# A change to a kernel

A Trainium2 kernel in Tile. Each change is traced through the code before it is run; then its result is given, and at the end why.

## The inputs

From the reference program:

~~~python
D_MODEL = 2048
BATCH = 1
SEQ = 256
DEPTH = 2
N_MIXERS = 2
N_MLSTM = (DEPTH + 1) // 2
N_FOX = DEPTH // 2
MLSTM_HEADS = 4
MLSTM_DQK = D_MODEL // (2 * MLSTM_HEADS)
MLSTM_DV = D_MODEL // MLSTM_HEADS
MLSTM_QK = MLSTM_HEADS * MLSTM_DQK
MLSTM_V = MLSTM_HEADS * MLSTM_DV
MLSTM_IN = 2 * MLSTM_QK + 2 * MLSTM_V + 2 * MLSTM_HEADS
MLSTM_CHUNK = 64
GATE_SOFTCAP = 15.0
FOX_HEAD_DIM = 128
FOX_HEADS = D_MODEL // FOX_HEAD_DIM
FOX_IN = 3 * D_MODEL + FOX_HEADS
Q_BLOCK = 128
FFN_MULT = 256
D_FF = ((8 * D_MODEL + 3 * FFN_MULT - 1) // (3 * FFN_MULT)) * FFN_MULT
EPS = 1e-6
kernel_name = "hybrid_mlstm_fox_adaln_trunk"
_drawn_inputs = setup_inputs
def setup_inputs(seed: int = 0) -> dict:
    key = jax.random.key(seed)
    ks = jax.random.split(key, 20)
    f32 = jnp.float32
    nrm = lambda k, shape, s: jax.random.normal(k, shape, f32) * s
    x = nrm(ks[0], (BATCH, SEQ, D_MODEL), 1.0)
    c = nrm(ks[1], (BATCH, D_MODEL), 1.0)
    ada_w = nrm(ks[2], (DEPTH, D_MODEL, 6 * D_MODEL), 0.5 * D_MODEL ** -0.5)
    ada_b = nrm(ks[3], (DEPTH, 6 * D_MODEL), 0.02)
    norm_mix_w = 1.0 + nrm(ks[4], (DEPTH, D_MODEL), 0.05)
    norm_ffn_w = 1.0 + nrm(ks[5], (DEPTH, D_MODEL), 0.05)
    mlstm_w_in = nrm(ks[6], (N_MLSTM, D_MODEL, MLSTM_IN), D_MODEL ** -0.5)
    b_i = nrm(ks[7], (N_MLSTM, MLSTM_HEADS), 0.1)
    b_f = jnp.linspace(3.0, 6.0, MLSTM_HEADS, dtype=f32)[None, :] + nrm(ks[8], (N_MLSTM, MLSTM_HEADS), 0.1)
    mlstm_b_gates = jnp.concatenate([b_i, b_f], axis=-1)
    mlstm_norm_w = 1.0 + nrm(ks[9], (N_MLSTM, MLSTM_V), 0.05)
    mlstm_w_out = nrm(ks[10], (N_MLSTM, MLSTM_V, D_MODEL), MLSTM_V ** -0.5)
    fox_w_in = nrm(ks[11], (N_FOX, D_MODEL, FOX_IN), D_MODEL ** -0.5)
    fox_b_f = 4.0 + nrm(ks[12], (N_FOX, FOX_HEADS), 0.5)
    fox_w_out = nrm(ks[13], (N_FOX, D_MODEL, D_MODEL), D_MODEL ** -0.5)
    ffn_w_gate_up = nrm(ks[14], (DEPTH, D_MODEL, 2 * D_FF), D_MODEL ** -0.5)
    ffn_w_down = nrm(ks[15], (DEPTH, D_FF, D_MODEL), D_FF ** -0.5)
    final_norm_w = 1.0 + nrm(ks[16], (D_MODEL,), 0.05)
    return {"x": x, "c": c, "ada_w": ada_w, "ada_b": ada_b,
            "norm_mix_w": norm_mix_w, "norm_ffn_w": norm_ffn_w,
            "mlstm_w_in": mlstm_w_in, "mlstm_b_gates": mlstm_b_gates,
            "mlstm_norm_w": mlstm_norm_w, "mlstm_w_out": mlstm_w_out,
            "fox_w_in": fox_w_in, "fox_b_f": fox_b_f, "fox_w_out": fox_w_out,
            "ffn_w_gate_up": ffn_w_gate_up, "ffn_w_down": ffn_w_down,
            "final_norm_w": final_norm_w}
def setup_inputs(seed=0):
    import zlib
    import numpy as np
    out = dict(_drawn_inputs(seed))
    spreads = {}
    factors = {'norm_mix_w': 3.048, 'mlstm_norm_w': 6.476, 'fox_b_f': 82.288}
    for name, (base, spread) in spreads.items():
        noise = np.random.default_rng([zlib.crc32(name.encode()), seed]).standard_normal(out[name].shape)
        drawn = base * np.exp(spread * noise) if base else spread * noise
        out[name] = __import__('jax').numpy.asarray(drawn.astype(out[name].dtype))
    for name, factor in factors.items():
        out[name] = (out[name] * factor).astype(out[name].dtype)
    return out
~~~

## The kernel

This version passes the check below. Parts that the changes do not touch are left out, as marked.

~~~python
from contextlib import ExitStack
from itertools import chain
import concourse.bass as bass
import concourse.tile as tile
from concourse import mybir
from concourse._compat import with_exitstack
from concourse.masks import make_identity
F32 = mybir.dt.float32
F32R = mybir.dt.float32r
BF16 = mybir.dt.bfloat16
AF = mybir.ActivationFunctionType
ALU = mybir.AluOpType
AX = mybir.AxisListType
ET = mybir.EngineType
P = 128
T = 256
D = 2048
KT = D // P
DFF = 5632
EPS = 1e-6
X_CUTS = ((0, 4), (4, 8), (8, 12), (12, 15), (15, 16))
NEG = -1e30
QN = (6, 9)
CFG = dict(first=4, pace=(1.0, 1.0, 1.0), n2=4, lr=(0.9, 0.9, 0.95, 1.0, 1.15), sr=0.95, nsplit=11,
    r0=(0.75, 0.7, 0.8, 0.5), fr=0.66, r1=(0.3, 0.3, 0.3, 0.3))
@with_exitstack
def kernel_body(
    ctx: ExitStack,
    tc: tile.TileContext,
    x, c, ada_w, params, w_in, w_gates, b_gates, w_out,
    fox_in, fox_gates, fox_b, fox_out, gate_up, down, final_norm_w, out,
):
    nc = tc.nc
    const = ctx.enter_context(tc.tile_pool(name="const", bufs=1))
    slots = ctx.enter_context(tc.tile_pool(name="slots", bufs=16))
    rawp = ctx.enter_context(tc.tile_pool(name="rawp", bufs=5))
    splitp = ctx.enter_context(tc.tile_pool(name="splitp", bufs=4))
    tmp = ctx.enter_context(tc.tile_pool(name="tmp", bufs=4))
    att = ctx.enter_context(tc.tile_pool(name="att", bufs=1))
    psum = ctx.enter_context(tc.tile_pool(name="psum", bufs=6, space=bass.MemoryType.PSUM))
    aux = ctx.enter_context(tc.tile_pool(name="aux", bufs=2, space=bass.MemoryType.PSUM))
    dram = ctx.enter_context(tc.tile_pool(name="dram", bufs=4, space=bass.MemoryType.DRAM))
    n_name = [0]
    def nm(s):
        n_name[0] += 1
        return f"{s}_{n_name[0]}"
    def slot(dt=F32):
        return slots.tile([P, 1024], dt, tag="slot", name=nm("slot"))
    def bank():
        return psum.tile([P, 512], F32, tag="mm", name=nm("mm"))
    def abank():
        return aux.tile([P, 512], F32, tag="aux", name=nm("aux"))
    def t512():
        return tmp.tile([P, 512], F32, tag="t512", name=nm("t512"))
    def t256():
        return t512()[:, :T]
    def small(shape, tag, dt=F32, bufs=2):
        return att.tile(shape, dt, tag=tag, name=nm(tag), bufs=bufs)
    ident = const.tile([P, P], F32, name="ident")
    make_identity(nc, ident)
    identb = const.tile([P, P], BF16, name="identb")
    make_identity(nc, identb)
    ones = const.tile([P, P], F32, name="ones")
    nc.gpsimd.memset(ones, 1.0)
    eps_t = const.tile([P, 1], F32, name="eps_t")
    nc.gpsimd.memset(eps_t, EPS)
    sel = const.tile([96, 16], BF16, name="sel")
    nc.gpsimd.memset(sel, 0.0)
# ... lines 69 to 73 left out
    mask = const.tile([P, P], BF16, name="mask")
    nc.gpsimd.memset(mask, 0.0)
    nc.gpsimd.affine_select(
        out=mask, in_=mask, pattern=[[-1, P]], compare_op=ALU.is_ge,
        fill=NEG, base=0, channel_multiplier=1,
    )
    crow = slot()[:1, :]
    crow2 = slot()[:1, :]
    nc.scalar.dma_start(crow, c[:, :1024])
    nc.scalar.dma_start(crow2, c[:, 1024:])
    prm = const.tile([P, 272], F32, name="prm")
    bg_m = const.tile([64, 1], F32, name="bg_m")
    nc.vector.memset(bg_m, 0.0)
    nc.gpsimd.dma_start(bg_m[0:4, :], b_gates[0, 0:4][:, None])
    nc.gpsimd.dma_start(bg_m[32:36, :], b_gates[0, 4:8][:, None])
    bg_f = const.tile([16, 1], F32, name="bg_f")
    nc.gpsimd.dma_start(bg_f, fox_b[0][:, None])
    mods = [const.tile([P, 96], F32, name=f"mods{i}") for i in range(2)]
    acc = [const.tile([P, 96], F32, name=f"acc{i}") for i in range(2)]
    g_raw = const.tile([P, KT, 8], F32, name="g_raw")
    junk0 = const.tile([P, 1], F32, name="junk0")
    R = const.tile([P, T], F32, name="R")
    X = const.tile([P, 2, D], F32, name="X")
    xs = [slot().rearrange("p (k t) -> p k t", t=T) for _ in range(4)]
    xT = [xs[k // 4][:, k % 4, :] for k in range(KT)]
    hT = const.tile([P, KT, 2 * T], F32R, name="hT")
    start_order = ctx.enter_context(ExitStack())
    start_order.enter_context(tc.manual_schedule(engines={ET.PE, ET.DVE, ET.Activation, ET.SP}))
    for i, (k0, k1) in enumerate(X_CUTS):
        nc.sync.dma_start(xs[k0 // 4][:, k0 % 4 : (k1 - 1) % 4 + 1, :], x[:, k0:k1, :])
        if i == 1:
            nc.sync.dma_start(prm, params)
    nc.gpsimd.dma_start(g_raw, w_gates)
    cs = const.tile([P, D], F32, name="cs")
    nc.vector.memset(junk0, 0.0)
    nc.scalar.activation(junk0, junk0, AF.Silu)
    cps = []
    for i, row in enumerate((crow, crow2)):
        for j in range(2):
            ps = bank()
            nc.tensor.matmul(
                ps, ones[:1, :P], row[:, 512 * j : 512 * (j + 1)], start=True, stop=True
            )
            cps.append(ps)
    def squares(i, eng):
        k0, k1 = X_CUTS[i]
        src = xs[k0 // 4][:, k0 % 4 : (k1 - 1) % 4 + 1, :].rearrange("p k t -> p (k t)")
        s = slot()[:, : (k1 - k0) * T]
        if eng is nc.scalar:
            nc.scalar.square(s, src)
        else:
            nc.vector.tensor_tensor(s, src, src, op=ALU.mult)
        return s
    def cond(i):
        nc.scalar.activation(cs[:, 512 * i : 512 * (i + 1)], cps[i], AF.Silu)
    sq = squares(0, nc.vector)
    s1 = squares(1, nc.scalar)
    cond(0)
    nc.vector.tensor_tensor(sq, sq, s1, op=ALU.add)
    s2 = squares(2, nc.scalar)
    cond(1)
    nc.vector.tensor_tensor(sq, sq, s2, op=ALU.add)
    s3 = squares(3, nc.scalar)
    s_end = squares(4, nc.scalar)
    cond(2)
    nc.vector.tensor_tensor(sq[:, : 3 * T], sq[:, : 3 * T], s3, op=ALU.add)
    cond(3)
    nw_mix = [prm[:, 0:16], prm[:, 16:32]]
    nw_ffn = [prm[:, 32:48], prm[:, 48:64]]
    nw_hs = prm[:, 64:80]
    adb = [prm[:, 80:176], prm[:, 176:272]]
    SH1, SC1, G1, SH2, SC2, G2 = range(6)
    for layer in range(2):
        for vec, nw in ((SC1, nw_mix), (SC2, nw_ffn)):
            b = adb[layer][:, 16 * vec : 16 * vec + 16]
            nc.vector.scalar_tensor_tensor(
                out=b, in0=b, scalar=1.0, in1=nw[layer], op0=ALU.add, op1=ALU.mult
            )
    def set_mods(layer, vec, k0, n):
        j = slice(16 * vec + k0, 16 * vec + k0 + n)
        m, a, b = mods[layer][:, j], acc[layer][:, j], adb[layer][:, j]
        if vec in (SC1, SC2):
            nw = (nw_mix if vec == SC1 else nw_ffn)[layer][:, k0 : k0 + n]
            if n == 1:
                nc.vector.scalar_tensor_tensor(
                    out=m, in0=a, scalar=nw, in1=b, op0=ALU.mult, op1=ALU.add
                )
                return
            nc.vector.tensor_tensor(m, a, nw, op=ALU.mult)
            a = m
        nc.vector.tensor_tensor(m, a, b, op=ALU.add)
    def ada_tile(layer, vec, k):
        j = 16 * vec + k
        raw = rawp.tile([P, D], F32, tag="raw", name=nm("ada"))
        nc.sync.dma_start(raw, ada_w[layer, j])
        nc.vector.scalar_tensor_tensor(
            out=raw, in0=raw, scalar=1.0, in1=cs, op0=ALU.mult, op1=ALU.mult,
            accum_out=acc[layer][:, j : j + 1],
        )
    background = []
    credit = [0.0]
    done = set()
    def want(layer, *vecs, halves=(0, 1)):
        for q in (q for h in halves for q in (2 * h, 2 * h + 1)):
            for v in vecs:
                background.extend((layer, v, k) for k in range(4 * q, 4 * q + 4))
    pending = []
    def grow_all():
        while pending:
            grow(*pending.pop(0))
    def bg(n):
        credit[0] += n
        while credit[0] >= 1.0 and background:
            credit[0] -= 1.0
            layer, v, k = background.pop(0)
            ada_tile(layer, v, k)
            if k % 4 == 3:
                set_mods(layer, v, k - 3, 4)
                done.add((layer, v, k // 4))
                if v in (G1, G2) and all((layer, v, q) in done for q in range(4)):
                    pending.append((layer, v))
        credit[0] = min(credit[0], 1.0)
    def need(layer, v, q):
        while (layer, v, q) not in done:
            assert background
            bg(1.0)
    steps = []
    later = []
    def settle(n=0):
        while len(later) > n:
            later.pop(0)()
    def drain(n=None):
        if steps:
            settle()
        for _ in range(len(steps) if n is None else min(n, len(steps))):
            steps.pop(0)()
    def tick(n, adv=1):
        drain(adv)
        grow_all()
        bg(n)
    def fetch(w, k0, nk, c0):
        raw = rawp.tile([P, nk, 512], F32, tag="raw", name=nm("raw"))
        nc.sync.dma_start(raw, w[c0 // 512, k0 // 4, :, k0 % 4 : k0 % 4 + nk, :])
        return raw
    def split(raw, j, aside=False):
        if aside:
            hi, lo = (slot(F32R).rearrange("p (k c) -> p k c", c=512) for _ in range(2))
        else:
            hi = splitp.tile([P, 2, 512], F32R, tag="hi", name=nm("hi"))
            lo = splitp.tile([P, 2, 512], F32R, tag="lo", name=nm("lo"))
        nc.scalar.copy(hi, raw[:, j : j + 2, :])
        nc.vector.tensor_tensor(lo, raw[:, j : j + 2, :], hi.bitcast(F32), op=ALU.subtract)
        return [(hi[:, i, :], lo[:, i, :]) for i in range(2)]
    def load_w(w, k0, nk, c0):
        raw = fetch(w, k0, nk, c0)
        return [p for j in range(0, nk, 2) for p in split(raw, j)]
    def mm_b(ps, hi, lo, rhs, first, last):
        def big():
            nc.tensor.matmul(ps, hi, rhs, start=first, stop=last, skip_group_check=True)
        def little():
            nc.tensor.matmul(
                ps[:, T:], lo, rhs[:, :T], start=False, stop=False, skip_group_check=True
            )
        if last:
# ... lines 238 to 242 left out
    def mm_t(ps, hi, lo, act, t, first, last):
        a = act[:, t * P : (t + 1) * P]
        b = act[:, T + t * P : T + (t + 1) * P]
        nc.tensor.matmul(ps, a, hi, start=first, stop=False, skip_group_check=True)
        nc.tensor.matmul(ps, a, lo, start=False, stop=False, skip_group_check=True)
        nc.tensor.matmul(ps, b, hi, start=False, stop=last, skip_group_check=True)
    def mm_a(ps, hi, lo, act, first, last):
        for t in range(2):
            mm_t(ps[t], hi, lo, act, t, first, last)
    def group_b(w, nk, c0, act, evac, bgn, adv=1):
        banks = [bank() for _ in range(4)]
        for k in range(0, nk, 4):
            ws = load_w(w, k, 4, c0)
            for m in range(4):
                cols = slice(m * P, (m + 1) * P)
                for j, (hi, lo) in enumerate(ws):
                    mm_b(
                        banks[m], hi[:, cols], lo[:, cols], act(k + j), k + j == 0, k + j == nk - 1
# ... lines 261 to 265 left out
    def flush():
        while late:
            late.pop(0)()
    def group_a(
        w, c0, act, bgn, adv=1, ka=0, kb=KT, row0=0, seed=None, banks=None, before=None, each=None
    ):
        begun = banks is not None or seed is not None
        if banks is None:
            banks = [bank() for _ in range(2)]
        if seed is not None:
            for t in range(2):
                nc.scalar.copy(banks[t], seed[:, t, :])
        for k in range(ka, kb, 4):
            if before:
                before(k)
            ws = load_w(w, row0 + k, 4, c0)
            flush()
            if each:
                each(k)
            for j, (hi, lo) in enumerate(ws):
                mm_a(banks, hi, lo, act(k + j), not begun and k + j == ka, k + j == kb - 1)
            tick(bgn, adv)
        return banks
    def copy_a(dst, banks):
        for t in range(2):
            nc.scalar.copy(dst[:, t, :], banks[t])
    def turned(src, i):
        ps = abank()
        for j in range(2):
            for t in range(2):
                nc.tensor.transpose(
                    ps[:, j * T + t * P : j * T + (t + 1) * P],
                    src[:, t, (2 * i + j) * P : (2 * i + j + 1) * P], ident,
                )
        return ps.rearrange("p (k t) -> p k t", t=T)
    def total(ps, out, scale=None):
        b = t256()
        nc.scalar.activation(b, ps[:, T:], AF.Copy, scale=1.0 if scale is None else scale)
        if scale is None:
            nc.vector.tensor_tensor(out, ps[:, :T], b, op=ALU.add)
        else:
            nc.vector.scalar_tensor_tensor(
                out=out, in0=ps[:, :T], scalar=scale, in1=b, op0=ALU.mult, op1=ALU.add
            )
    def split_act(src, dst):
        nc.scalar.copy(dst[:, :T], src)
        nc.vector.tensor_tensor(dst[:, T:], src, dst[:, :T].bitcast(F32), op=ALU.subtract)
    def rstd_from(ss, scale):
        r = small([P, 2], "rstd")[:, : ss.shape[1]]
        nc.scalar.activation(r, ss, AF.Sqrt, bias=eps_t, scale=scale)
        nc.vector.reciprocal(r, r)
        return r
    def ready_sqrt(src):
        junk = small([P, 1], "warm")
        nc.scalar.square(junk, src)
        nc.scalar.activation(junk, junk, AF.Sqrt)
    def norm_tile(k, layer, sc, sh):
        a = mods[layer][:, 16 * sc + k : 16 * sc + k + 1]
        b = mods[layer][:, 16 * sh + k : 16 * sh + k + 1]
        t1 = t256()
        nc.vector.scalar_tensor_tensor(
            out=t1, in0=xT[k], scalar=a, in1=R, op0=ALU.mult, op1=ALU.mult
        )
        dst = hT[:, k, :]
        nc.scalar.activation(dst[:, :T], t1, AF.Identity, bias=b)
        nc.vector.scalar_tensor_tensor(
            out=dst[:, T:], in0=t1, scalar=b, in1=dst[:, :T].bitcast(F32),
            op0=ALU.add, op1=ALU.subtract,
        )
    def h_act(k):
        return hT[:, k, :]
    rows = {}
    def grow(layer, vec):
        ps = abank()
        cols = mods[layer][:, 16 * vec : 16 * vec + 16]
        nc.tensor.transpose(ps[:16, :P], cols, ident)
        g = t512()[:16, :P]
        nc.scalar.copy(g, ps[:16, :P])
        flat = dram.tile([16, P], F32, tag="row", name=nm("row"))
        nc.gpsimd.dma_start(flat, g)
        if (layer, vec) == (1, G2):
            dst = [cs]
        else:
            dst = [slot() for _ in range(2)]
        src = flat.rearrange("a b -> (a b)")
        n = D // len(dst)
        for i, d in enumerate(dst):
            nc.gpsimd.dma_start(d, src[n * i : n * (i + 1)][None, :].to_broadcast([P, n]))
        rows[layer, vec] = [
            d[:, 512 * i : 512 * (i + 1)] for d in dst for i in range(n // 512)
        ]
    class Residual:
        def __init__(self, layer, g, last):
            for q in range(4):
                need(layer, g, q)
            grow_all()
            self.G, self.last = rows[layer, g], last
            if last:
                self.ss = small([P, 2, 4], "ss")
        def __call__(self, i, t, ps, squared=True):
            m = t512()
            cols = X[:, t, 512 * i : 512 * (i + 1)]
            nc.vector.tensor_tensor(m, ps, self.G[i], op=ALU.mult)
            nc.vector.tensor_tensor(cols, cols, m, op=ALU.add)
            if self.last and squared:
                self.square(i, t)
        def square(self, i, t):
            nc.scalar.activation(
                t512(), X[:, t, 512 * i : 512 * (i + 1)], AF.Square,
                accum_out=self.ss[:, t, i : i + 1],
            )
        def both(self, i, banks):
            for t in range(2):
                self(i, t, banks[t])
        def before_last(self):
            part = small([P, 2], "part")
            nc.vector.tensor_reduce(
                out=part, in_=self.ss[:, :, 0:3], axis=AX.X, op=ALU.add
            )
            self.bias = small([P, 2], "sbias")
            nc.vector.tensor_scalar(self.bias, part, 1.0 / D, EPS, op0=ALU.mult, op1=ALU.add)
        def rstd(self, t):
            r = small([P, 1], "rstd1")
            nc.scalar.activation(
                r, self.ss[:, t, 3:4], AF.Sqrt, bias=self.bias[:, t : t + 1], scale=1.0 / D
            )
            nc.vector.reciprocal(r, r)
            return r
    class Norm:
        def __init__(self, res, layer, sc, sh):
            self.res, self.layer, self.sc, self.sh = res, layer, sc, sh
            self.r, self.x, self.ps, self.f = {}, {}, {}, {}
        def rstd(self, t):
            self.r[t] = self.res.rstd(t)
        def scale(self, t, q, eng=None):
            if q % 2 == 0:
                self.x[t, q // 2] = slot()
            dst = self.x[t, q // 2][:, 512 * (q % 2) : 512 * (q % 2) + 512]
            src = X[:, t, 512 * q : 512 * (q + 1)]
            if q % 2 == 0:
                nc.vector.tensor_scalar(dst, src, self.r[t], None, op0=ALU.mult)
            else:
                nc.scalar.activation(dst, src, AF.Copy, scale=self.r[t])
        def turn(self, t, q, n=1):
            src = self.x[t, q // 2][:, 512 * (q % 2) : 512 * (q % 2) + 512]
            self.ps[t, q] = []
            for _ in range(n):
                ps = abank()
                for j in range(4):
                    cols = slice(j * P, (j + 1) * P)
                    nc.tensor.transpose(ps[:, cols], src[:, cols], ident)
                self.ps[t, q].append(ps)
        def one(self, dst, ps, q, j, eng):
            k = 4 * q + j
            m = mods[self.layer]
            a = m[:, 16 * self.sc + k : 16 * self.sc + k + 1]
            b = m[:, 16 * self.sh + k : 16 * self.sh + k + 1]
            src = ps[:, j * P : (j + 1) * P]
            if eng is nc.scalar:
                nc.scalar.activation(dst, src, AF.Identity, scale=a, bias=b)
            else:
                nc.vector.tensor_scalar(dst, src, a, b, op0=ALU.mult, op1=ALU.add)
        def high(self, t, q):
            need(self.layer, self.sc, q)
            need(self.layer, self.sh, q)
            self.f[t, q] = f = t512().rearrange("p (k t) -> p k t", t=P)
            for j in range(4):
                self.one(hT[:, 4 * q + j, t * P : (t + 1) * P], self.ps[t, q][0], q, j, nc.scalar)
                self.one(f[:, j, :], self.ps[t, q][1], q, j, nc.vector)
        def low(self, t, q):
            hi = hT[:, 4 * q : 4 * q + 4, t * P : (t + 1) * P]
            lo = hT[:, 4 * q : 4 * q + 4, T + t * P : T + (t + 1) * P]
            nc.vector.tensor_tensor(lo, self.f[t, q], hi.bitcast(F32), op=ALU.subtract)
        def affine(self, t, q):
            need(self.layer, self.sc, q)
            need(self.layer, self.sh, q)
            self.f[t, q] = f = t512().rearrange("p (k t) -> p k t", t=P)
            for j in range(4):
                self.one(
                    f[:, j, :], self.ps[t, q][0], q, j, nc.scalar if q % 2 == 0 else nc.vector
                )
            nc.scalar.copy(hT[:, 4 * q : 4 * q + 4, t * P : (t + 1) * P], f)
            self.low(t, q)
        def rest(self, t, q):
            self.turn(t, q)
            self.affine(t, q)
    def bridge(w, row0, nk, c0, act, res, i, norm, w2, heads, rate=0.0):
        tb = [bank() for _ in range(2)]
        for k in range(0, nk - 8, 4):
# ... lines 455 to 465 left out
        def last(t, *js):
            for j in js:
                mm_t(tb[t], *tail[j], act(nk - 8 + j), t, False, j == 7)
        hb = {c: [bank() for _ in range(2)] for c in heads[:2]}
        def begin(t, n):
            ps = hb[heads[n]][t]
            for j, (hi, lo) in enumerate(head[n]):
                a = h_act(j)[:, t * P : (t + 1) * P]
                nc.tensor.matmul(ps, a, hi, start=j == 0, stop=False, skip_group_check=True)
                nc.tensor.matmul(ps, a, lo, start=False, stop=False, skip_group_check=True)
            for j, (hi, lo) in enumerate(head[n]):
                b = h_act(j)[:, T + t * P : T + (t + 1) * P]
                nc.tensor.matmul(ps, b, hi, start=False, stop=False, skip_group_check=True)
# ... lines 479 to 511 left out
    def carry_on(w2, hb, norm, rate):
        todo = [(0, 2), (1, 2), (0, 3), (1, 3)]
        def each(k):
            if todo:
                norm.rest(*todo.pop(0))
            if todo:
                norm.scale(*todo[0])
        for k in (4, 8):
            for n, (c, banks) in enumerate(hb.items()):
                group_a(w2, c, h_act, rate, ka=k, kb=k + 4, banks=banks, each=each if n < 2 else None)
    def scratch(n):
        tiles = []
        def get():
            if not tiles:
                sl = slot()
                tiles.extend(sl[:n, T * i : T * (i + 1)] for i in range(4))
            return tiles.pop(0)
        return get
    def log_sigmoid(xv, new):
        e, u = new(), new()
        nc.scalar.activation(e, xv, AF.Abs)
        nc.scalar.activation(e, e, AF.Exp, scale=-1.0)
        nc.vector.tensor_scalar(u, e, 1.0, None, op0=ALU.add)
        nc.vector.scalar_tensor_tensor(
            out=e, in0=u, scalar=-1.0, in1=e, op0=ALU.add, op1=ALU.subtract
        )
        nc.scalar.activation(u, u, AF.Ln)
# ... lines 539 to 543 left out
    def split3(u, n, new):
        u3 = att.tile([96, T], BF16, tag="u3", name=nm("u3"), bufs=1)
# ... lines 546 to 549 left out
        nc.vector.tensor_copy(p, u)
        nc.scalar.copy(u3[0:n, :], p)
        nc.vector.tensor_tensor(r, u, p, op=ALU.subtract)
        nc.vector.tensor_copy(p2, r)
        nc.scalar.copy(u3[32 : 32 + n, :], p2)
        nc.vector.tensor_tensor(r, r, p2, op=ALU.subtract)
        nc.scalar.copy(u3[64 : 64 + n, :], r)
        return u3
    def gate_weights(raw, pieces):
        ws = []
        for k in range(0, KT, 8):
            g = slot(F32R).rearrange("p (k c) -> p k c", c=P)
            nc.gpsimd.memset(g.bitcast(F32), 0.0)
            s = 0
            for at, m in pieces:
                src = raw[:, k : k + 8, s : s + m]
                hi = g[:, :, at : at + m]
                nc.scalar.copy(hi, src)
                nc.vector.tensor_tensor(
                    g[:, :, 64 + at : 64 + at + m], src, hi.bitcast(F32), op=ALU.subtract
                )
                s += m
            for j in range(8):
                ws.append(g[:, j, :])
        return ws
    def gate_rows(gw, n, new):
        ps = bank()
        for k in range(KT):
            nc.tensor.matmul(ps, gw[k], h_act(k), start=k == 0, stop=k == KT - 1)
        g = new()[:n, :]
        b = new()[:n, :]
        nc.scalar.copy(b, ps[64 : 64 + n, :T])
        nc.vector.tensor_tensor(b, ps[:n, T:], b, op=ALU.add)
        nc.vector.tensor_tensor(g, ps[:n, :T], b, op=ALU.add)
        return g
    causal = ((0, P), (T, 2 * T))
    def logits(u3, h, ps, stop):
        nc.tensor.matmul(
            ps.rearrange("p (t s) -> p t s", t=2), sel[:, h : h + 1].to_broadcast([96, P]),
            u3[:, None, :].to_broadcast([96, 2, T]),
            start=True, stop=False, skip_group_check=True,
        )
        nc.tensor.matmul(
            ps.rearrange("p (b s) -> p b s", b=4)[:, 0::3, :], identb,
            mask[:, None, :].to_broadcast([P, 2, P]),
            start=False, stop=stop, skip_group_check=True,
        )
    packed = ((0, P), (P, 3 * P))
    def x_block(t, j):
        ps = abank()
        for i in range(4):
            nc.tensor.transpose(
                ps[:, i * P : (i + 1) * P], xT[4 * j + i][:, t * P : (t + 1) * P], ident
            )
        nc.scalar.copy(X[:, t, 512 * j : 512 * (j + 1)], ps)
    ready_sqrt(eps_t)
    x_block(0, 0)
    ssb = bank()
    parts = [sq[:, T * i : T * (i + 1)] for i in range(4)] + [s_end]
    for t in range(2):
        for i, src in enumerate(parts):
            nc.tensor.matmul(
                ssb[:, t : t + 1], src[:, t * P : (t + 1) * P], ones[:, :1],
                start=i == 0, stop=i == len(parts) - 1,
            )
    r0 = small([P, 2], "rstd")
    nc.scalar.activation(r0, ssb[:, :2], AF.Sqrt, bias=eps_t, scale=1.0 / D)
    x_block(1, 0)
    def row_scale():
        nc.vector.reciprocal(r0, r0)
        dg = t256().rearrange("p (t c) -> p t c", t=2)
        nc.vector.tensor_tensor(
            dg, ident[:, None, :].to_broadcast([P, 2, P]), r0[:, :, None].to_broadcast([P, 2, P]),
            op=ALU.mult,
        )
        ps = bank()
        nc.tensor.matmul(ps[:, :T], ones, dg, start=True, stop=True)
        nc.scalar.copy(R, ps[:, :T])
        for t in range(2):
            x_block(t, 1)
    w = w_in
    COLS = [2048 + 512 * i for i in range(8)] + [0, 1024, 512, 1536]
    SP = [None] * 12
    FIRST, N2 = CFG["first"], CFG["n2"]
    full = {}
    def norm_full(k):
        a = mods[0][:, 16 * SC1 + k : 16 * SC1 + k + 1]
        b = mods[0][:, 16 * SH1 + k : 16 * SH1 + k + 1]
        t1 = t256()
        nc.vector.scalar_tensor_tensor(
            out=t1, in0=xT[k], scalar=a, in1=R, op0=ALU.mult, op1=ALU.mult
        )
        full[k] = f = t256()
        nc.scalar.activation(f, t1, AF.Identity, bias=b)
        split_act(f, hT[:, k, :])
    def early():
        for k in range(KT):
            for vec in (SC1, SH1):
                ada_tile(0, vec, k)
                if k == 0 and vec == SC1:
                    row_scale()
                set_mods(0, vec, k, 1)
                if vec == SC1:
                    yield
            if k < 4:
                norm_full(k)
            else:
                norm_tile(k, 0, SC1, SH1)
            at[0] = k + 1
            yield
    at = [0]
    gen = early()
    def upto(k):
        while at[0] < k:
            next(gen)
    owe = [0.0]
    def pace(n):
        owe[0] += n
        while owe[0] >= 1.0:
            owe[0] -= 1.0
            next(gen, None)
    vbanks = [[bank(), bank()] if i < 3 else [abank(), abank()] for i in range(FIRST)]
    for k in range(4):
        upto(k + 1)
        for i in range(0, FIRST, 2):
            raw = slot()
            for h in range(2):
                nc.sync.dma_start(
                    raw[:, 512 * h : 512 * (h + 1)], w[COLS[i + h] // 512, 0, :, k, :]
                )
            for h in range(2):
                for t in range(2):
                    nc.tensor.matmul(
                        vbanks[i + h][t], full[k][:, t * P : (t + 1) * P],
                        raw[:, 512 * h : 512 * (h + 1)], start=k == 0, stop=k == 3,
                    )
    start_order.close()
    for t in range(2):
        for j in (2, 3):
            steps.append(lambda t=t, j=j: x_block(t, j))
    def keep(i, banks, func=AF.Copy):
        if SP[i] is None:
            SP[i] = slot().rearrange("p (t c) -> p t c", t=2)
        for t in range(2):
            nc.scalar.activation(SP[i][:, t, :], banks[t], func)
    for i in range(FIRST):
        later.append(lambda i=i: keep(i, vbanks[i]))
    def unit(i, ka, kb, rate, func=AF.Copy, adv=1):
        if len(later) > 2:
            settle(2)
        banks = [bank() for _ in range(2)]
        seeded = SP[i] is not None
        if seeded:
            for t in range(2):
                nc.scalar.copy(banks[t], SP[i][:, t, :])
        for k in range(ka, kb, 4):
            upto(k + 4)
            ws = load_w(w, k, 4, COLS[i])
            settle(1)
            for j, (hi, lo) in enumerate(ws):
                mm_a(banks, hi, lo, h_act(k + j), not seeded and k + j == ka, k + j == kb - 1)
            if at[0] < KT:
                if ka == 4:
                    drain(1)
                pace(rate)
            else:
                tick(rate, adv)
        later.append(lambda: keep(i, banks, func))
    PACE = CFG["pace"]
    settle(2)
    for i in range(FIRST, 12):
        unit(i, 0, 4, PACE[0])
    for i in range(12):
        unit(i, 4, 8, PACE[1])
    for i in range(N2):
        unit(i, 8, 12, PACE[2])
    upto(KT)
    start = [12 if i < N2 else 8 for i in range(12)]
    LR = CFG["lr"]
    want(0, G1)
    want(0, SC2, SH2, halves=(0,))
    gw = gate_weights(g_raw, [(0, 4), (32, 4)])
    unit(0, start[0], KT, LR[0])
    new64, new = scratch(64), scratch(4)
    g = gate_rows(gw, 64, new64)
    nc.scalar.activation(g, g, AF.Identity, bias=bg_m)
    nc.scalar.activation(g, g, AF.Tanh, scale=1.0 / 15.0)
    li = new()
    nc.vector.tensor_scalar(li, g[0:4, :], 15.0, None, op0=ALU.mult)
    fp = new()
    nc.scalar.activation(fp, g[32:36, :], AF.Copy, scale=15.0)
    lf = log_sigmoid(fp, new)
    cb, one = new(), new()
    nc.gpsimd.memset(one, 1.0)
    nc.vector.tensor_tensor_scan(
        out=cb, data0=one, data1=lf, initial=0.0, op0=ALU.mult, op1=ALU.add
    )
    nc.vector.tensor_tensor(li, li, cb, op=ALU.subtract)
    M = new()
# ... lines 749 to 752 left out
    nc.gpsimd.memset(negs, 0.0)
    nc.vector.tensor_scalar(negs[0:4, :], M, -1.0, None, op0=ALU.mult)
    nc.vector.tensor_tensor(cb, cb, M, op=ALU.add)
    nc.scalar.activation(negs[32:36, :], cb, AF.Copy, scale=-1.0)
    u3 = split3(li, 4, new)
    negT = small([P, 2, 64], "negT", bufs=1)
    em = small([P, 2, 4], "em", bufs=1)
    def gate_cols():
        ps = abank()
        for t in range(2):
            nc.tensor.transpose(
                ps[:, 64 * t : 64 * t + 64], negs[:, t * P : (t + 1) * P], ident[:64, :64]
            )
        nc.vector.tensor_copy(negT, ps[:, :128].rearrange("p (t c) -> p t c", t=2))
        nc.scalar.activation(em, negT[:, :, 32:36], AF.Exp)
    y = [None] * 8
    def act_tile(lst, k):
        return lst[k // 2][:, k % 2, :]
    def new_act():
        return slot(F32R).rearrange("p (k t) -> p k t", t=2 * T)
    def weights_t(W, WT):
        ps = abank()
        for i in range(3):
            cols = slice(i * P, (i + 1) * P)
            nc.tensor.transpose(ps[:, cols], W[:, cols], ident)
        nc.scalar.copy(WT, ps[:, : 3 * P])
    def mlstm_head(hd, q, k):
        st = {}
        def scores():
            U = abank()
            logits(u3, hd, U, True)
            buf = slot()
            W = buf[:, : 3 * P]
# ... lines 786 to 791 left out
            S = abank()
# ... lines 793 to 813 left out
        def flip():
            weights_t(st["W"], st["WT"])
        def mix():
# ... lines 817 to 821 left out
            for t in range(2):
                H = abank()
# ... lines 824 to 862 left out
    def interleave(*lists):
        return [f for fs in zip(*lists) for f in fs]
    def keep_t(c0, bgn, scale=None, adv=1, layer_w=0):
        if layer_w == 0:
            i = COLS.index(c0)
# ... lines 868 to 870 left out
            def flip():
                for i in range(2):
                    nc.scalar.copy(o[:, 2 * i : 2 * i + 2, :], turned(sp, i))
# ... lines 874 to 899 left out
    def project_out(wo, res, bgn, adv, upto, norm, w2, heads):
        act = lambda k: act_tile(y, k)
        for i in range(3):
            res.both(i, group_a(
                wo, 512 * i, act, bgn, adv, before=lambda k: drain() if k >= upto else None
            ))
        return bridge(wo, 0, KT, 1536, act, res, 3, norm, w2, heads)
# ... lines 907 to 909 left out
    def pair(t):
        return t.rearrange("p (t c) -> p t c", t=2)
    def ffn(layer, begun, norm, rates, nsplit=0, srate=0.0, nxt=None):
# ... lines 913 to 915 left out
        part = {}
# ... lines 917 to 923 left out
        for n, c0 in enumerate(cols[:nsplit]):
# ... lines 925 to 939 left out
        rate = rates[0]
        def column(c0):
            seed = part.pop(c0, None)
            banks = begun.pop(c0, None)
            ka = 12 if banks else 8 if seed is not None else 0
            return group_a(wgu, c0, h_act, rate, ka=ka, seed=seed, banks=banks)
# ... lines 946 to 955 left out
            def flip(i):
                acts[first + i] = dst = new_act()
                ps = turned(sg, i)
                nc.scalar.copy(dst[:, :, :T], ps)
                nc.vector.tensor_tensor(
                    dst[:, :, T:], ps, dst[:, :, :T].bitcast(F32), op=ALU.subtract
                )
# ... lines 963 to 979 left out
    def to_fox(wd, row0, nk, act, res):
        nonlocal norm
        norm = Norm(res, 1, SC1, SH1)
        return bridge(wd, row0, nk, 1536, act, res, 3, norm, fox_in, [2 * D + 512 * i for i in range(3)])
# ... lines 984 to 991 left out
    def fox_head(hd, q, k):
        st = {}
        def scores():
            S = abank()
# ... lines 996 to 1004 left out
            W = buf[:, : 3 * P]
# ... lines 1006 to 1021 left out
        def flip():
            weights_t(st["W"], st["WT"])
        def mix():
            v, WT = vals[hd // 4][:, :, hd % 4 * P : (hd % 4 + 1) * P], st["WT"]
            if hd % 2 == 0:
                y[hd // 2] = new_act()
            O = abank()
            nc.tensor.matmul(
                O[:, :T], v[:, 0, :], WT[:, :T], start=True, stop=False, skip_group_check=True
            )
            nc.tensor.matmul(
                O[:, P:T], v[:, 1, :], WT[:, T:], start=False, stop=True, skip_group_check=True
            )
            split_act(O[:, :T], act_tile(y, hd))
        return [scores, flip, mix]
    def keep_v(banks):
        v = pair(slot())
        copy_a(v, banks)
        return v
    FR = CFG["fr"]
# ... lines 1042 to 1048 left out
    nc.scalar.activation(g, g, AF.Identity, bias=bg_f)
# ... lines 1050 to 1054 left out
    )
    nc.vector.tensor_scalar(cum, cum, -1.0, None, op0=ALU.mult)
    u3 = split3(cum, 16, new)
    for i in range(4):
# ... lines 1059 to 1064 left out
        drain()
        steps.extend(interleave(*[
            fox_head(4 * i + j, q[:, j, :], k[:, j, :]) for j in range(4)
        ]))
    res = Residual(1, G1, True)
    norm = Norm(res, 1, SC2, SH2)
    begun = project_out(fox_out, res, FR, 2, 12, norm, gate_up[1], [0, DFF, 512])
    def finish(wd, row0, nk, act, res):
        fw = [slot() for _ in range(2)]
        for i in range(2):
            nc.sync.dma_start(
                fw[i],
                final_norm_w[1024 * i : 1024 * (i + 1)][None, :].to_broadcast([P, 1024]),
            )
        fo = [[slot() for _ in range(2)] for _ in range(2)]
        def cut(buf, i):
            return buf[i // 2][:, 512 * (i % 2) : 512 * (i % 2) + 512]
        banks = [bank() for _ in range(2)]
        for k in range(0, nk - 8, 4):
            ws = load_w(wd, row0 + k, 4, 1536)
            for t in range(2):
                nc.vector.tensor_tensor(
                    cut(fo[t], k // 4), X[:, t, 128 * k : 128 * k + 512], cut(fw, k // 4),
                    op=ALU.mult,
                )
            for j, (hi, lo) in enumerate(ws):
                mm_a(banks, hi, lo, act(k + j), k + j == 0, False)
        ready_sqrt(eps_t)
        res.before_last()
        pairs = []
        for k in (nk - 8, nk - 4):
            pairs.extend((p, k + j) for j, p in enumerate(load_w(wd, row0 + k, 4, 1536)))
        for t in range(2):
            for (hi, lo), k in pairs:
                mm_t(banks[t], hi, lo, act(k), t, False, k == nk - 1)
            res(3, t, banks[t])
            r = res.rstd(t)
            for j in range(2):
                for c in range(2):
                    o = cut(fo[t], 2 * j + c)
                    if j + c == 2:
                        nc.vector.scalar_tensor_tensor(
                            out=o, in0=X[:, t, 1536:], scalar=r, in1=cut(fw, 3),
                            op0=ALU.mult, op1=ALU.mult,
                        )
                    elif c == 0:
                        nc.scalar.activation(o, o, AF.Copy, scale=r)
                    else:
                        nc.vector.tensor_scalar(o, o, r, None, op0=ALU.mult)
                nc.sync.dma_start(
                    out[0, t * P : (t + 1) * P, 1024 * j : 1024 * (j + 1)], fo[t][j]
                )
    ffn(1, begun, norm, CFG["r1"], nxt=finish)
_OUTS = [((1, 256, 2048), 'float32')]
def _laid_out(inputs):
    import numpy as np
    a = {k: np.asarray(v) for k, v in inputs.items()}
    def tiles(w):
        k, n = w.shape
        return w.reshape(k // 512, 4, P, n // 512, 512).transpose(3, 0, 2, 1, 4)
    def columns(v):
        return v.reshape(-1, P).T
    def gates(w):
        return w[:, 6144:].reshape(KT, P, -1).transpose(1, 0, 2)
    w_in, fox = a["mlstm_w_in"][0], a["fox_w_in"][0]
    return {
        "x": a["x"][0].reshape(T, KT, P).transpose(2, 1, 0),
        "c": a["c"],
        "ada_w": a["ada_w"].transpose(0, 2, 1).reshape(2, 96, P, D),
        "params": np.concatenate(
            [columns(a[n]) for n in ("norm_mix_w", "norm_ffn_w", "mlstm_norm_w", "ada_b")], axis=1
        ),
        "w_in": tiles(w_in[:, :6144]),
        "w_gates": gates(w_in),
        "b_gates": a["mlstm_b_gates"],
        "w_out": tiles(a["mlstm_w_out"][0]),
        "fox_in": tiles(fox[:, :6144]),
        "fox_gates": gates(fox),
        "fox_b": a["fox_b_f"],
        "fox_out": tiles(a["fox_w_out"][0]),
        "gate_up": np.stack([tiles(w) for w in a["ffn_w_gate_up"]]),
        "down": np.stack([tiles(w) for w in a["ffn_w_down"]]),
        "final_norm_w": a["final_norm_w"],
    }
def kernel(**inputs):
# ... lines 1150 to 1156 left out
    for name, a in _laid_out(inputs).items():
        a = _np.ascontiguousarray(a)
        arrays[f"in_{name}_dram"] = a
        args.append(nc.dram_tensor(f"in_{name}_dram", a.shape, _mybir.dt.from_np(a.dtype), kind="ExternalInput").ap())
    for i, (shape, dtype) in enumerate(_OUTS):
        dt = _mybir.dt.from_np(_np.dtype(dtype))
        args.append(nc.dram_tensor(f"out_{i}_dram", shape, dt, kind="ExternalOutput").ap())
    with _tile.TileContext(nc) as tc:
        kernel_body(tc, *args)
    r = _run(nc, [arrays], core_ids=[0])
    got = tuple(r.results[0][f"out_{i}_dram"] for i in range(len(_OUTS)))
    return got[0]
~~~

## The check

Each version is built for the chip and then run in the instruction-level simulator with its race detector on. The run must end, and the outputs must be finite and agree with the reference within bounds. A version can fail by a data race, a semaphore race, a deadlock, NaN or inf, wrong values, a read of memory that it has not written, or a refusal by the build. The simulator fills memory that was never written with NaN and refuses most reads of bytes that still belong to an earlier tile. Tile gives a tile its slot at its first write; tiles of one tag take their slots in the order in which the code first writes them, while other ready work may be reordered; a deadlock over slots is found when the kernel is built.

## Change 1, to the kernel above

~~~diff
--- before.py
+++ after.py
@@ -18,7 +18,7 @@
 KT = D // P
 DFF = 5632
 EPS = 1e-6
-X_CUTS = ((0, 4), (4, 8), (8, 12), (12, 15), (15, 16))
+X_CUTS = ((0, 0, 1024), (0, 1024, 2048), (1, 0, 1024), (1, 1024, 1536), (1, 1536, 2048))
 NEG = -1e30
 QN = (6, 9)
 CFG = dict(first=4, pace=(1.0, 1.0, 1.0), n2=4, lr=(0.9, 0.9, 0.95, 1.0, 1.15), sr=0.95, nsplit=11,
@@ -92,20 +92,19 @@
     acc = [const.tile([P, 96], F32, name=f"acc{i}") for i in range(2)]
     g_raw = const.tile([P, KT, 8], F32, name="g_raw")
     junk0 = const.tile([P, 1], F32, name="junk0")
-    R = const.tile([P, T], F32, name="R")
+    ss0 = const.tile([P, 2, 4], F32, name="ss0")
     X = const.tile([P, 2, D], F32, name="X")
-    xs = [slot().rearrange("p (k t) -> p k t", t=T) for _ in range(4)]
-    xT = [xs[k // 4][:, k % 4, :] for k in range(KT)]
     hT = const.tile([P, KT, 2 * T], F32R, name="hT")
     start_order = ctx.enter_context(ExitStack())
     start_order.enter_context(tc.manual_schedule(engines={ET.PE, ET.DVE, ET.Activation, ET.SP}))
-    for i, (k0, k1) in enumerate(X_CUTS):
-        nc.sync.dma_start(xs[k0 // 4][:, k0 % 4 : (k1 - 1) % 4 + 1, :], x[:, k0:k1, :])
+    for i, (t, c0, c1) in enumerate(X_CUTS):
+        nc.sync.dma_start(X[:, t, c0:c1], x[:, t, c0:c1])
         if i == 1:
             nc.sync.dma_start(prm, params)
     nc.gpsimd.dma_start(g_raw, w_gates)
     cs = const.tile([P, D], F32, name="cs")
     nc.vector.memset(junk0, 0.0)
+    nc.vector.memset(ss0, 0.0)
     nc.scalar.activation(junk0, junk0, AF.Silu)
     cps = []
     for i, row in enumerate((crow, crow2)):
@@ -115,28 +114,27 @@
                 ps, ones[:1, :P], row[:, 512 * j : 512 * (j + 1)], start=True, stop=True
             )
             cps.append(ps)
-    def squares(i, eng):
-        k0, k1 = X_CUTS[i]
-        src = xs[k0 // 4][:, k0 % 4 : (k1 - 1) % 4 + 1, :].rearrange("p k t -> p (k t)")
-        s = slot()[:, : (k1 - k0) * T]
+    def square0(i, eng):
+        t, c0, c1 = X_CUTS[i]
+        src = X[:, t, c0:c1]
+        junk = slot()[:, : c1 - c0]
+        col = ss0[:, t, i - 2 * t : i - 2 * t + 1]
         if eng is nc.scalar:
-            nc.scalar.square(s, src)
+            nc.scalar.activation(junk, src, AF.Square, accum_out=col)
         else:
-            nc.vector.tensor_tensor(s, src, src, op=ALU.mult)
-        return s
+            nc.vector.scalar_tensor_tensor(
+                out=junk, in0=src, scalar=1.0, in1=src, op0=ALU.mult, op1=ALU.mult, accum_out=col
+            )
     def cond(i):
         nc.scalar.activation(cs[:, 512 * i : 512 * (i + 1)], cps[i], AF.Silu)
-    sq = squares(0, nc.vector)
-    s1 = squares(1, nc.scalar)
+    square0(0, nc.vector)
     cond(0)
-    nc.vector.tensor_tensor(sq, sq, s1, op=ALU.add)
-    s2 = squares(2, nc.scalar)
+    square0(1, nc.scalar)
     cond(1)
-    nc.vector.tensor_tensor(sq, sq, s2, op=ALU.add)
-    s3 = squares(3, nc.scalar)
-    s_end = squares(4, nc.scalar)
+    square0(2, nc.vector)
+    square0(3, nc.scalar)
     cond(2)
-    nc.vector.tensor_tensor(sq[:, : 3 * T], sq[:, : 3 * T], s3, op=ALU.add)
+    square0(4, nc.scalar)
     cond(3)
     nw_mix = [prm[:, 0:16], prm[:, 16:32]]
     nw_ffn = [prm[:, 32:48], prm[:, 48:64]]
@@ -155,12 +153,13 @@
         if vec in (SC1, SC2):
             nw = (nw_mix if vec == SC1 else nw_ffn)[layer][:, k0 : k0 + n]
             if n == 1:
-                nc.vector.scalar_tensor_tensor(
-                    out=m, in0=a, scalar=nw, in1=b, op0=ALU.mult, op1=ALU.add
-                )
+                nc.scalar.activation(m, a, AF.Identity, bias=b, scale=nw)
                 return
             nc.vector.tensor_tensor(m, a, nw, op=ALU.mult)
             a = m
+        elif n == 1:
+            nc.scalar.activation(m, a, AF.Identity, bias=b)
+            return
         nc.vector.tensor_tensor(m, a, b, op=ALU.add)
     def ada_tile(layer, vec, k):
         j = 16 * vec + k
@@ -196,7 +195,7 @@
     def need(layer, v, q):
         while (layer, v, q) not in done:
             assert background
-            bg(1.0)
+            print('FORCED',layer,v,q,background[0]); bg(1.0)
     steps = []
     later = []
     def settle(n=0):
@@ -323,9 +322,7 @@
         a = mods[layer][:, 16 * sc + k : 16 * sc + k + 1]
         b = mods[layer][:, 16 * sh + k : 16 * sh + k + 1]
         t1 = t256()
-        nc.vector.scalar_tensor_tensor(
-            out=t1, in0=xT[k], scalar=a, in1=R, op0=ALU.mult, op1=ALU.mult
-        )
+        nc.scalar.activation(t1, xT[k // 4][:, k % 4, :], AF.Copy, scale=a)
         dst = hT[:, k, :]
         nc.scalar.activation(dst[:, :T], t1, AF.Identity, bias=b)
         nc.vector.scalar_tensor_tensor(
@@ -595,38 +592,21 @@
             start=False, stop=stop, skip_group_check=True,
         )
     packed = ((0, P), (P, 3 * P))
-    def x_block(t, j):
-        ps = abank()
-        for i in range(4):
-            nc.tensor.transpose(
-                ps[:, i * P : (i + 1) * P], xT[4 * j + i][:, t * P : (t + 1) * P], ident
-            )
-        nc.scalar.copy(X[:, t, 512 * j : 512 * (j + 1)], ps)
     ready_sqrt(eps_t)
-    x_block(0, 0)
-    ssb = bank()
-    parts = [sq[:, T * i : T * (i + 1)] for i in range(4)] + [s_end]
-    for t in range(2):
-        for i, src in enumerate(parts):
-            nc.tensor.matmul(
-                ssb[:, t : t + 1], src[:, t * P : (t + 1) * P], ones[:, :1],
-                start=i == 0, stop=i == len(parts) - 1,
-            )
-    r0 = small([P, 2], "rstd")
-    nc.scalar.activation(r0, ssb[:, :2], AF.Sqrt, bias=eps_t, scale=1.0 / D)
-    x_block(1, 0)
-    def row_scale():
-        nc.vector.reciprocal(r0, r0)
-        dg = t256().rearrange("p (t c) -> p t c", t=2)
-        nc.vector.tensor_tensor(
-            dg, ident[:, None, :].to_broadcast([P, 2, P]), r0[:, :, None].to_broadcast([P, 2, P]),
-            op=ALU.mult,
-        )
-        ps = bank()
-        nc.tensor.matmul(ps[:, :T], ones, dg, start=True, stop=True)
-        nc.scalar.copy(R, ps[:, :T])
+    tot = small([P, 2], "part")
+    nc.vector.tensor_reduce(out=tot, in_=ss0, axis=AX.X, op=ALU.add)
+    r0 = rstd_from(tot, 1.0 / D)
+    xT = {}
+    def x_quad(q):
+        xn = slot().rearrange("p (t c) -> p t c", t=2)
         for t in range(2):
-            x_block(t, 1)
+            nc.scalar.activation(
+                xn[:, t, :], X[:, t, 512 * q : 512 * (q + 1)], AF.Copy, scale=r0[:, t : t + 1]
+            )
+        xT[q] = slot().rearrange("p (k t) -> p k t", t=T)
+        for i in range(2):
+            nc.scalar.copy(xT[q][:, 2 * i : 2 * i + 2, :], turned(xn, i))
+    x_quad(0)
     w = w_in
     COLS = [2048 + 512 * i for i in range(8)] + [0, 1024, 512, 1536]
     SP = [None] * 12
@@ -635,19 +615,16 @@
     def norm_full(k):
         a = mods[0][:, 16 * SC1 + k : 16 * SC1 + k + 1]
         b = mods[0][:, 16 * SH1 + k : 16 * SH1 + k + 1]
-        t1 = t256()
-        nc.vector.scalar_tensor_tensor(
-            out=t1, in0=xT[k], scalar=a, in1=R, op0=ALU.mult, op1=ALU.mult
-        )
         full[k] = f = t256()
-        nc.scalar.activation(f, t1, AF.Identity, bias=b)
+        nc.scalar.activation(f, xT[0][:, k, :], AF.Identity, bias=b, scale=a)
         split_act(f, hT[:, k, :])
     def early():
         for k in range(KT):
+            if k and k % 4 == 0:
+                settle()
+                x_quad(k // 4)
             for vec in (SC1, SH1):
                 ada_tile(0, vec, k)
-                if k == 0 and vec == SC1:
-                    row_scale()
                 set_mods(0, vec, k, 1)
                 if vec == SC1:
                     yield
@@ -684,9 +661,6 @@
                         raw[:, 512 * h : 512 * (h + 1)], start=k == 0, stop=k == 3,
                     )
     start_order.close()
-    for t in range(2):
-        for j in (2, 3):
-            steps.append(lambda t=t, j=j: x_block(t, j))
     def keep(i, banks, func=AF.Copy):
         if SP[i] is None:
             SP[i] = slot().rearrange("p (t c) -> p t c", t=2)
@@ -1128,7 +1102,7 @@
         return w[:, 6144:].reshape(KT, P, -1).transpose(1, 0, 2)
     w_in, fox = a["mlstm_w_in"][0], a["fox_w_in"][0]
     return {
-        "x": a["x"][0].reshape(T, KT, P).transpose(2, 1, 0),
+        "x": a["x"][0].reshape(2, P, D).transpose(1, 0, 2),
         "c": a["c"],
         "ada_w": a["ada_w"].transpose(0, 2, 1).reshape(2, 96, P, D),
         "params": np.concatenate(
~~~

### Trace

1. Hunks in order.
- `X_CUTS` becomes (t, c0, c1) triples.
- `R` and the four `xs` slots go; const `ss0` [128,2,4] arrives. x is DMAed straight into `X[:, t, c0:c1]`; `ss0` is memset.
- `square0` replaces `squares`: junk output in tag "slot", sums into a column of `ss0`.
- `set_mods` with n == 1 moves to ScalarE activations with pointer bias and scale.
- `need` gains a print.
- `norm_tile` reads `xT[k // 4][:, k % 4, :]` through a ScalarE Copy with `scale=a`.
- `x_block`, `ssb`, `row_scale` go; `tot` (tag "part"), `r0` (tag "rstd") and `x_quad` (two slots, two "aux" banks) arrive.
- `norm_full` is one Identity activation from `xT[0]`.
- `early` calls `settle(); x_quad(k // 4)` at k = 4, 8, 12.
- The `x_block` entries of `steps` go.
- Host layout of x becomes [P, 2, D].

2. Layout. `reshape(2, P, D).transpose(1, 0, 2)` gives x[p, t, d] = token t·128+p. The old `x_block(t, j)` left the same arrangement in `X`. The cuts cover t=0: 0–1024, 1024–2048; t=1: 0–1024, 1024–1536, 1536–2048. All of `X` is written before any read.

3. `ss0` columns, `i - 2 * t`: i=0→[0,0], i=1→[0,1], i=2→[1,0], i=3→[1,1], i=4→[1,2]. Five distinct columns. Are [0,2], [0,3], [1,3] unwritten at the reduce? `nc.vector.memset(ss0, 0.0)` fills them with zero. Junk widths 1024, 1024, 1024, 512, 512 fit a slot. The VectorE form has both SBUF inputs at partition 0, so the different-quadrant hang cannot arise. With op1 mult, does the accumulator sum? `ada_tile` relies on `op1=ALU.mult, accum_out=` for a dot product with `cs`, which is a sum, so this gives Σx².

4. `tensor_reduce` over X of [128,2,4] yields `tot` [128,2]. `rstd_from` slices `[:, : ss.shape[1]]` = 2 columns and computes 1/sqrt(tot/2048+eps). Both results are complete before `x_quad(0)` reads `r0`, by tracked tile dependencies. Tag "rstd" has 2 bufs; `r0` now lives until `x_quad(3)`. Printed lines show no other "rstd" tile before then; any later callers of `rstd_from` would sit in omitted lines.

5. `x_quad(q)`: `xn[:, t, :]` is [128,512] = X columns 512q.. times r0[:, t]. `turned(xn, i)` transposes columns (2i+j)·128 of half t into `ps[:, j*T + t*P]`; i=1, j=1 reads 384–512, in range. Result [feature, k, token]; `xT[q][:, 2i:2i+2, :]` receives features of k = 4q+2i+j. Four transposes into disjoint columns of one bank accumulate nothing. Both `xn` and `xT[q]` are fully written before being read.

6. Values. The old code formed x·a·R + b. New `norm_full`: func(scale·in+bias) = a·(x·r)+b. New `norm_tile`: t1 = a·(x·r), then the unchanged lines add b. `set_mods` SC1: nw·acc + b, as before; SH1: acc + b. Operands are fp32 SBUF [128,1] pointers; the Trainium skill, "ScalarE: Activation LUTs", states that scale and bias may be per-partition pointers applied as one fused multiply-add. No bias accompanies any Copy.

7. "aux" tag, 2 bufs, start phase. `x_quad(0)` takes both banks and frees each at its ScalarE copy. `vbanks[3] = [abank(), abank()]` are first written at k=0 matmuls, later in PE program order than the transposes; the copies need only those transposes. No cycle.

8. Does `x_quad(1)` meet aux banks still held by `vbanks[3]`? In the k-loop `upto(4)` stops at the yield after `at[0] = 4`, so k=4 has not begun. `later` = keep0..keep3; `settle(2)` emits keep0, keep1. `unit(4, 0, 4)`: len 2, no settle; banks take the freed "mm" slots; `settle(1)` emits keep2; matmuls; `pace(1.0)` calls `next(gen)`, entering k=4. There `settle()` emits keep3, which reads both aux banks, and only then `x_quad(1)` transposes. That `settle()` closes the cycle. Without it the ScalarE order would be at stake.

9. `settle()` inside `unit`. Can it keep a unit whose matmuls are not yet emitted? A unit appends its own keep after its loop, so only finished units are in `later`. From `upto(k + 4)`: units 4–11 of the first pass give 8 nexts, two per k, so `at[0]` = 8 at the end; `unit(0, 4, 8)` finds `upto(8)` met and its pace enters k=8 with `x_quad(2)`. The twelve paces reach k=13; k=12 enters at the ninth (`unit(8, 4, 8)`). Every entry is through `pace`, after the matmuls. `seeded` is read at unit start; SP[i] was kept many units earlier, now no later than before. Seeding onto banks with set written-bits is not altered: six "mm" slots are all fully matmul-written by `vbanks[0..2]`, and the removed `ssb` and `row_scale` banks only precede those.

10. "slot" pressure, 16 bufs. Start: crow, crow2, five junk, xn, xT[0] = 9, then eight `raw`, 17 tiles in total; crow and junk tiles free early without depending on later work (junk has no reader, release follows its write). The 17th waits for a free one and finds it. At k=4: SP0–3, xn, xT[1]. At k=8: SP0–11 (12), xn, xT[2] = 14, xT[1] freed after `norm_tile(7)`. At k=12: 12 + 2 again. `gate_weights` takes 2 after `upto(KT)`, once xT[3] is read by `norm_tile(15)`. The old code held `xs[2]`, `xs[3]` here; the peak does not exceed 16.

11. Removed blocks. `drain(1)` at ka == 4 now sees empty `steps` and does nothing; its `settle()` is lost. Then `later` is drained by `settle(1)` in each unit: at most previous unit, current unit and one more hold banks, 6 of 6. In unit n: banks seeded by ScalarE while `later` holds keeps n−2, n−1; three pairs live, keep n−2 is emitted at `settle(1)`. Unit n+1 starts with n−1, n live: fits. "t512" use falls: `norm_full` holds full[0..3], 4 of 4, until the k=3 matmuls; `ready_sqrt` uses other tags, `x_quad` uses none, and `norm_tile(4)` comes after those matmuls. `cps` banks free at `cond`, before `vbanks`.

12. Manual schedule order on ScalarE: squares wait for SP DMAs issued first; `x_quad(0)` waits for VectorE reduce and reciprocal, which precede `ada_tile` in program order. Program order is a valid dependency order, and step 10 shows slots available. Table switches cost time only. The print runs at build time and changes nothing. Omitted: bridge, ffn, mlstm_head and the other listed functions; their use of `R` or `xT` cannot be seen.

13. Weighing. No unwritten read, value change or allocation cycle was found. The riskiest new access is the `x_quad(1)` transpose into an aux bank held by `vbanks[3]`, closed by `settle()` before `x_quad(k // 4)`. Residual risk is a slot deadlock at build. The forecast is a pass.

Verdict before the run: it passes the check (chance of passing: 80 in 100).

### Result

The version passed the check.

## Why change 1 passed

A near version deadlocked:

~~~text
DeadlockException: Deadlock detected!
Tile u3_1676_9215 (needed by I-9216, InstMemset from kernel.py::543) is waiting for a slot of tag 'u3' of pool 'att' (bufs=1); all of that tag's slots are held by u3_288_1553.
Tile aux_59_356 (needed by I-357, InstMatmult from kernel.py::295) is waiting for a slot of tag 'aux' of pool 'aux' (bufs=2); all of that tag's slots are held by aux_25_200, aux_26_201.
Tile mm_81_462 (needed by I-477, InstMatmult from kernel.py::245) is waiting for a slot of tag 'mm' of pool 'psum' (bufs=6); all of that tag's slots are held by mm_49_313, mm_50_314, mm_62_372, mm_63_373, mm_72_419, mm_73_420.
[cut]
~~~

From that version to this one:

~~~diff
--- before.py
+++ after.py
@@ -622,4 +622,5 @@
         for k in range(KT):
             if k and k % 4 == 0:
+                settle()
                 x_quad(k // 4)
             for vec in (SC1, SH1):
~~~

The weak point is `x_quad(1)`, which needs an "aux" bank (bufs=2) while `vbanks[3]` holds both. `settle(2)` and `settle(1)` in `unit(4, 0, 4)` emit `keep` 0 to 2; then `pace` enters k=4 with `keep(3)` still in `later`. The added `settle()` emits it first: it copies both banks into `SP[3]` and frees them before `turned` writes.

Counting `nm` calls ties the message to the code: aux_25 and aux_26 are `vbanks[3]`, aux_59 is the first `turned` of `x_quad(1)`, mm_49/50, mm_62/63 and mm_72/73 are the banks of units 4, 5, 6, and mm_81 is unit 7.

The deciding rule comes from the check's description: tiles of one tag are first written in code order. Without `settle()`, `xT[1] = slot()` is written before `SP[3] = slot()`. `xT[1]` needs the transposes, these need an aux bank, and the banks need `keep(3)`, which writes `SP[3]`. The message is cut and shows no "slot" line, so this last link is likely, not printed. Later keeps queue behind it, which explains the "mm" wait; the `u3` wait is likely downstream.

In the original kernel the late `x_block` calls sat in `steps` and were first drained in `unit(0, 4, 8)`, after `unit(5, 0, 4)` had emitted `keep(3)`; they also write `X`, not a tile of tag "slot". The pass is a simulator result; a chip run is not run.

The trace in hindsight. Step 8 decided it: it found `keep(3)` pending at k=4 and named `settle()`; its counts hold.

Step 8, "the ScalarE order would be at stake": no fixed ScalarE order applies there, since `start_order.close()` comes earlier; the link is likely the first-write order of tag "slot", `xT[1]` before `SP[3]`.

Step 11, "holds full[0..3], 4 of 4, until the k=3 matmuls", is false: each `full[k]` is last read by the matmuls of its own k.

Step 3 inferred the summing accumulator from `ada_tile`. Steps 4, 10 and 12 rested partly on left-out lines (any later "rstd" users, slot peak, uses of `R` or `xT`). The pass settles these and step 13's doubt about a slot deadlock, for build and simulator.

To carry over. When a change moves a PSUM allocation into a generator or deferred step, list which tiles of that tag are still held at that point and where their release is emitted. If all of that tag's slots are held, and the release first-writes a tile of a tag that the new code writes earlier with a write that itself needs one of the held slots (as `xT[1]` does), emit the release before the new code.
